# A change to a kernel

A Trainium2 kernel in raw Bass. Each change is traced through the code before it is run; then its result is given, and at the end why.

## The inputs

From the reference program:

~~~python
D_MODEL = 2048
BATCH = 1
SEQ = 256
DEPTH = 1
CTX_LEN = 256
GRID_W = 64
N_DIR = 2
D_MIX = D_MODEL
SSD_WIDTH = D_MIX // 2
GDN_WIDTH = D_MIX - SSD_WIDTH
SSD_HEAD_DIM = 64
SSD_HEADS = SSD_WIDTH // SSD_HEAD_DIM
SSD_GROUPS = 2
SSD_HEADS_PER_GROUP = SSD_HEADS // SSD_GROUPS
SSD_STATE = 128
SSD_CONV_DIM = SSD_WIDTH + 2 * SSD_GROUPS * SSD_STATE
GDN_HEAD_DIM = 128
GDN_HEADS = GDN_WIDTH // GDN_HEAD_DIM
GDN_CONV_DIM = 3 * GDN_WIDTH
CONV_K = 5
CHUNK = 128
EPS = 1e-6
OFF_XBC = D_MIX
OFF_DT = OFF_XBC + SSD_CONV_DIM
OFF_QKV = OFF_DT + N_DIR * SSD_HEADS
OFF_BETA = OFF_QKV + GDN_CONV_DIM
OFF_ALPHA = OFF_BETA + N_DIR * GDN_HEADS
IN_DIM = OFF_ALPHA + N_DIR * GDN_HEADS
DEPTH_2 = 2
ATTN_WIDTH = D_MODEL // 2
CONV_WIDTH = D_MODEL - ATTN_WIDTH
N_HEADS = 8
HEAD_DV = ATTN_WIDTH // N_HEADS
HEAD_DK = HEAD_DV // 2
N_CONV_GROUPS = 8
CONV_K_2 = 3
D_FF = 4 * D_MODEL
NUM_BUCKETS = 32
MAX_DISTANCE = 128
MAX_EXACT = NUM_BUCKETS // 2
Q_BLOCK = 128
NEG = -1e30
def setup_inputs(seed=0):
    out = dict(first_inputs(seed))
    for name, value in second_inputs(seed + 1).items():
        if name != "x":
            out[name + "_2"] = value
    return out
def setup_inputs(seed=0):
    import zlib
    import numpy as np
    out = dict(_drawn_inputs(seed))
    spreads = {}
    factors = {'conv_ssd_b': 4.064,
     'ssd_d': 2.739,
     'gdn_norm_w': 3.864,
     'q_norm_g_2': 7.083,
     'k_norm_g_2': 5.802,
     'lambda_q1_2': 2.673,
     'subln_g_2': 4.763}
    for name, (base, spread) in spreads.items():
        noise = np.random.default_rng([zlib.crc32(name.encode()), seed]).standard_normal(out[name].shape)
        drawn = base * np.exp(spread * noise) if base else spread * noise
        out[name] = jnp.asarray(drawn.astype(out[name].dtype))
    for name, factor in factors.items():
        out[name] = (out[name] * factor).astype(out[name].dtype)
    return out
~~~

## The kernel

This version passes the check below. Parts that the changes do not touch are left out, as marked.

~~~python
import math
import numpy as np
import concourse.bass as bass
from concourse import mybir
from contextlib import ExitStack
F32 = mybir.dt.float32
F32R = mybir.dt.float32r
ACT = mybir.ActivationFunctionType
ALU = mybir.AluOpType
AX = mybir.AxisListType
ds = bass.ds
P = 128
D = 2048
KT = D // P
L = 256
T = 512
C = T // P
ROW = 64
HG = 8
# ... lines 20 to 25 stand in the diff
DK = 64
BUCKETS = 32
# ... lines 28 to 35 stand in the diff
U_WOUT = U_SSD + 2 * TS
# ... lines 37 to 46 stand in the diff
N_CONST = KEEP + (6 + 2 * LEVELS) * P
DIST = 384
# ... lines 49 to 69 left out
    def put(name, k, a):
        at = CONST[name] + k * P
        out[:, at:at + P] = a
# ... lines 73 to 90 left out
def bucket_rows():
# ... lines 92 to 96 left out
    large = exact + (ratio * np.float32(BUCKETS - exact)).astype(np.int32)
# ... lines 98 to 103 stand in the diff
        self.n = c + i * (4 * groups)
        self.raw = c % RAW
        self.turn = c // RAW + i * groups
        self.slot = c % SPL
        self.bank = c % 2
    def ahead(self, k):
        return Unit(self.c + k, self.i, self.groups)
class Chain:
    def __init__(self, eng, sem):
        self.eng, self.sem, self.base, self.n = eng, sem, 0, 0
    def begin(self, i, per, start=0):
        self.before, self.per = self.base + self.n, per
        self.base, self.n = i * per + (self.before - start * per), 0
    def end(self, turns):
        assert self.n == self.per, f"{self.n} counted instructions in a turn, not {self.per}"
        self.base, self.n = self.before + turns * self.per, 0
    def add(self, instruction):
        instruction.then_inc(self.sem, 1)
        self.n += 1
    def wait(self):
        self.eng.wait_ge(self.sem, self.base + self.n)
    def link(self, instruction):
        self.add(instruction)
        self.wait()
def build(nc, stream, x_dram, const_dram, bucket_dram, par_dram, rel_dram, out_dram, scratch):
    ctx = ExitStack()
    with ctx:
        def sem(name):
            return ctx.enter_context(nc.semaphore(name))
        arena = ctx.enter_context(nc.sbuf_tensor("arena", [P, 53200], F32))
        top = {"at": 0}
        def put(name, cols, dt=F32, at=None):
            if at is None:
                at = top["at"]
                top["at"] = at + 4 * cols
            assert at + 4 * cols <= 4 * 53200, (name, at + 4 * cols - 4 * 53200)
            assert at % 32 == 0, (name, at)
            return nc.alloc_sbuf_tensor_at(name, [P, cols], dt, offset=ARENA0 + at)
        ARENA0 = nc.sbuf_base - 4 * 53200
        raw = [put(f"raw{r}", D) for r in range(RAW)]
        w_hi = [put(f"w_hi{s}", D, F32R) for s in range(SPL)]
        w_lo = [put(f"w_lo{s}", D, F32R) for s in range(SPL)]
        a_hi = put("a_hi", KT * T, F32R)
        a_lo = put("a_lo", KT * T, F32R)
        X_RES = top["at"]
# ... lines 149 to 151 left out
        by_dist = put("by_dist", DIST, at=4 * (RAW * D + 2 * SPL * D + 2 * KT * T + 16 + DIST))
        keep = put("keep", KEEP)
# ... lines 154 to 159 stand in the diff
        wk_s = put("wk_s", TS * 80)
        scans = top["at"]
        xr = put("xr", KT * T)
# ... lines 163 to 175 stand in the diff
        top["at"] = scans
        g_pad = [put(f"g_pad{j}", w) for j, w in enumerate((272, 528, 528))]
        g_acc = [put(f"g_acc{j}", w, at=X_RES + 4 * a) for j, (w, a) in enumerate(((264, 0), (520, 264), (520, 784)))]
# ... lines 179 to 204 left out
        s_C = put("s_C", 8 * P)
# ... lines 206 to 211 stand in the diff
        h_lo = put("h_lo", KT * L, F32R)
        mo = put("mo", KT * L, at=shared + 4 * KT * L)
        bias = put("bias", 2 * HEADS * L, at=4 * (RAW * D + 2 * SPL * D + KT * L))
# ... lines 215 to 232 left out
        psum = [ctx.enter_context(nc.psum_tensor(f"bank{k}", [P, 512], F32)) for k in range(8)]
        def K(name, k=0, w=P):
            at = CONST[name] + k * P
            return keep[:, at:at + w] if at < KEEP else masks[:, at - KEEP:at - KEEP + w]
        def par(name, k=0, w=1):
            at = PAR[name][0]
            return pars[:, ds(at + k, w)] if not isinstance(k, int) else pars[:, at + k:at + k + w]
# ... lines 240 to 247 stand in the diff
            vn_mm vn_ready s_mm s_ready o_mm osq_ready oss o_rs head_done bc_pad bc_conv bc_ready b_turned
# ... lines 249 to 254 left out
        S = {n: sem(n) for n in names}
        def split_act(act, u):
            act.wait_ge(raw_ready[u.raw], (u.turn + 1) * 16)
            if u.c >= SPL:
                act.wait_ge(unit_done, u.n - SPL + 1)
            act.copy(w_hi[u.slot][:], raw[u.raw][:]).then_inc(hi_ready, 1)
# ... lines 261 to 277 stand in the diff
            acc = psum[u.bank][:, 0:n]
            first, final = (order[0], order[-1]) if order else (0, KT - 1)
            for k in order or range(*part):
                if comes and k in comes[1]:
                    pe.wait_ge(comes[0], comes[1][k])
                wh, wl = (w[u.slot][:, k * P:(k + 1) * P] for w in (w_hi, w_lo))
                pe.matmul(acc, wh, lo[:, k, 0:n], start=(k == first), stop=False)
                pe.matmul(acc, wl, hi[:, k, 0:n], start=False, stop=False)
                last = pe.matmul(acc, wh, hi[:, k, 0:n], start=False, stop=(k == final))
            if part[1] == KT:
                last.then_inc(unit_done, 1)
        u_hi3, u_lo3 = (a[:].rearrange("p (k t) -> p k t", t=T) for a in (a_hi, a_lo))
        y_hi3, y_lo3 = (a[:, 0:KT * L].rearrange("p (k t) -> p k t", t=L) for a in (a_hi, a_lo))
        h_hi3, h_lo3 = (a[:].rearrange("p (k t) -> p k t", t=L) for a in (h_hi, h_lo))
        def leave(eng, k):
            eng.drain().then_inc(S["left"], 1)
            eng.wait_ge(S["left"], 4 * k)
        def d3(ap, n):
            return ap.rearrange("p (a b) -> p a b", b=n)
# ... lines 297 to 302 left out
        def bc(ap2, n):
            return ap2.unsqueeze(2).broadcast_to([P, ap2.shape[1], n])
# ... lines 305 to 307 left out
        def tiles(eng, g, per, body, own=None):
            if g == 0:
                with eng.Fori(0, 2) as i:
                    if own:
                        own.begin(i, per)
                    for t in range(2):
                        body(i, t, True)
                if own:
                    own.end(2)
            else:
                for t in range(4, TS):
                    body(0, t, t + 1 < TS)
# ... lines 320 to 330 left out
        def _(sp):
# ... lines 332 to 349 stand in the diff
                sp.dma_start(out_dram[q * 512:(q + 1) * 512, :].rearrange("(k p) t -> p k t", p=P),
                             d3(x_res[:, q * 4 * L:(q + 1) * 4 * L], L)).then_inc(S["out_done"], 16)
            sp.wait_ge(S["out_done"], 64)
            sp.wait_ge(S["rel_out"], 32)
        @block.gpsimd
        def _(pool):
            own = Chain(pool, S["pool_own"])
# ... lines 357 to 383 stand in the diff
            with pool.Fori(0, HG) as i:
                pool.wait_ge(S["s_ready"], i * 6 + 1)
                pool.tensor_copy(g_w[:], wk_g[:, ds(i * 48, 48)]).then_inc(S["gw_ready"], 1)
                pool.wait_ge(S["l_ready"], i + 1)
                for level in range(LEVELS):
# ... lines 389 to 392 left out
                    for d in range(2):
                        m = pool.tensor_tensor(d3(g_M[level % 2][:, d * 512:d * 512 + 512], P),
# ... lines 395 to 408 stand in the diff
            for e in range(1 + 2 * LAYERS):
# ... lines 410 to 414 left out
                src, ready, at = (mo, S["mo_ready"], 0) if e == 0 else (x_res, S["sx_upd"], (e - 1) * KT)
# ... lines 416 to 435 left out
        def _(pe):
# ... lines 437 to 447 left out
            pe.wait_ge(S["ld_par"], 32)
# ... lines 449 to 486 stand in the diff
                        unit_mm(pe, Unit(U_GDN + 4 + j, i), u_hi3, u_lo3, T if j in (1, 2) else L, part=(k0, k1))
# ... lines 488 to 531 left out
                for step in range(4):
# ... lines 533 to 549 left out
                    for d in range(2):
# ... lines 551 to 554 left out
                        if step < 3:
                            mm(psum[2 + d][:, 0:P], g_ke[:, b * P:(b + 1) * P], v, start=True, stop=True).then_inc(S["s_mm"], 1)
                        if step >= 2:
                            a = d * 2 + c
                            m = mm(psum[4][:, c * P:(c + 1) * P], v, g_A[:, a * P:(a + 1) * P],
                                   start=False, stop=(step == 3), skip_group_check=True)
                m.then_inc(S["o_mm"], 1)
# ... lines 562 to 573 stand in the diff
            unit_mm(pe, Unit(U_SSD + 1), u_hi3, u_lo3, L)
# ... lines 575 to 581 left out
            for g in range(2):
                def tile(i, t, more):
# ... lines 584 to 598 left out
# ... lines 599 to 604 stand in the diff
                        for c in range(2):
                            o = psum[7][e * 64:e * 64 + 64, c * P:(c + 1) * P]
                            for d in range(2):
# ... lines 608 to 611 left out
                                m = mm(o, s_H[:, s:s + 64], s_C[:, b * P:(b + 1) * P], start=False, stop=(d == 1),
                                       skip_group_check=True)
                    m.then_inc(S["y_mm"], 1)
                tiles(pe, g, 0, tile)
                pe.wait_ge(S["grp_sq"], g + 1)
# ... lines 617 to 623 stand in the diff
            pe.wait_ge(S["turned_ready"], 16)
            for k in range(8):
                if k >= 6:
                    pe.wait_ge(S["flip_read"], k - 5)
                mm(psum[2 + k % 6][:], K("flip"), turned[:, k * 512:(k + 1) * 512], start=True, stop=True).then_inc(S["flip_mm"], 1)
# ... lines 629 to 707 left out
        def _(act):
            own = Chain(act, S["act_own"])
            f = act.activation
            def root(out, in_, tmp, scale, last, bias=None):
                own.link(f(tmp, in_, ACT.Ln, bias=EPS_C, scale=scale))
# ... lines 713 to 761 stand in the diff
                bank = psum[v.bank]
                m = act.copy(rows4(g_pad[j][:, 2:PADW]), d3(bank[:, 0:L], ROW))
                if j:
                    m = act.copy(g_pad[j][:, PADW:PADW + L], bank[:, L:T])
                m.then_inc(S["pad_ready"], 1)
                split_act(act, v.ahead(2))
# ... lines 768 to 774 left out
            def head(i, more):
# ... lines 776 to 819 left out
                f(g_X[:, 0:L], psum[4][:, 0:L], ACT.Square).then_inc(S["osq_ready"], 1)
# ... lines 821 to 828 stand in the diff
            act.preload_act_table_set(LOG_EXP)
            with act.Fori(0, HG - 1) as i:
                own.begin(i, 3)
# ... lines 832 to 838 stand in the diff
                act.wait_ge(unit_done, u.n + 1)
# ... lines 840 to 873 left out
            for g in range(2):
                def tile(i, t, more):
# ... lines 876 to 878 left out
                    f(s_C[:, T:2 * T], psum[4][:], ACT.Exp).then_inc(S["s_exp"], 1)
# ... lines 880 to 883 left out
# ... lines 884 to 890 stand in the diff
            act.dma_start(d3(x_res[:], L), x_dram[:, 0:L].rearrange("(k p) t -> p k t", p=P)).then_inc(S["x_loaded"], 16)
            def projected4(i):
                for j in range(4):
                    u = Unit(U_WOUT + j, i)
                    act.wait_ge(unit_done, u.n + 1)
                    act.copy(mo[:, ds(i * (4 * L) + j * L, L)], psum[u.bank][:, 0:L]).then_inc(S["mo_ready"], 1)
# ... lines 897 to 921 left out
            for l in range(LAYERS):
# ... lines 923 to 987 left out
                for kind, q in MLP_ORDER:
                    def turn_(i, j):
                        u = Unit(c + j, i)
                        if kind == "up":
                            at = (l * FQ + q) * KT + j + 1
                            act.wait_ge(unit_done, u.n + 1)
                            f(hbuf[:, (j % 2) * L:(j % 2) * L + L], psum[u.bank][:, 0:L], ACT.Relu).then_inc(S["relu_ready"], 1)
                            split_act(act, u.ahead(2))
# ... lines 996 to 1004 stand in the diff
            own = Chain(dve, S["dve_own"])
            tt, ts, stt = dve.tensor_tensor, dve.tensor_scalar, dve.scalar_tensor_tensor
            def conv(pad, acc, n, weight):
                own.link(ts(acc[:, 0:n], pad[:, 0:n], weight(0), None, ALU.mult))
                for k in range(1, TAPS):
                    m = stt(acc[:, 0:n], pad[:, k:k + n], weight(k), acc[:, 0:n], ALU.mult, ALU.add)
# ... lines 1011 to 1042 stand in the diff
            dve.wait_ge(S["sm_soft"], 1)
# ... lines 1044 to 1049 stand in the diff
                b = d3(psum[3][:, d * 192:d * 192 + 192], 48)
                dve.tensor_copy(cum3[:, :, d * 16:d * 16 + 16], b[:, :, d * 16:d * 16 + 16])
# ... lines 1052 to 1057 stand in the diff
                return wk_g[:].rearrange("p (h k d c) -> p h k d c", k=6, d=2, c=C)[:, :, kind]
# ... lines 1059 to 1064 left out
            for d in range(2):
# ... lines 1066 to 1068 left out
                tt(head_cols(3)[:, :, d], by_head(tm3[:, :, 64:80])[:, :, d], by_head(exp3[:, :, 32:48])[:, :, d], ALU.mult)
# ... lines 1070 to 1090 stand in the diff
                for d in range(2):
# ... lines 1092 to 1150 left out
                dve.wait_ge(S["o_rs"], i + 1)
# ... lines 1152 to 1166 stand in the diff
                dve.wait_ge(S["bc_pad"], j + 1)
                if j:
                    dve.wait_ge(S["bc_ready"], j)
                conv(s_pad, s_acc, 520 if j < 2 else 262,
                     lambda k: par("conv_ssd", (8 + j) * TAPS + k)).then_inc(S["bc_conv"], 1)
            def conv_tile(i, t):
# ... lines 1173 to 1178 stand in the diff
            for g in range(2):
                def tile(i, t, more):
# ... lines 1181 to 1191 left out
# ... lines 1192 to 1197 stand in the diff
                    for d in range(2):
# ... lines 1199 to 1221 left out
                    dve.wait_ge(S["y_mm"], i * 2 + (t + 1))
# ... lines 1223 to 1234 stand in the diff
                tt(a_lo[:, x], x_res[:, x], a_hi[:, x], ALU.subtract).then_inc(S["y_ready"], 1)
            lam = d3(par("lam", 0, LAYERS * 4 * DK), DK)
            own.link(tt(d3(b_s[:, 0:4 * DK], DK), lam[:, 0:8:2], lam[:, 1:8:2], ALU.mult))
            dve.tensor_reduce(small[:, 16:20], d3(b_s[:, 0:4 * DK], DK), AX.X, ALU.add).then_inc(S["lam_d"], 1)
# ... lines 1239 to 1265 left out
                def low(g):
                    dve.wait_ge(S["h_hi_ready"], e * 8 + g + 1)
                    tt(h_lo[:, g * T:(g + 1) * T], hbuf[:, (g % 2) * T:(g % 2) * T + T], h_hi[:, g * T:(g + 1) * T],
                       ALU.subtract).then_inc(S["h_ready2"], 1)
# ... lines 1270 to 1279 left out
            for l in range(LAYERS):
# ... lines 1281 to 1345 left out
                def add_to_x(i, c, j, signal):
                    u = Unit(c + j, i)
                    dve.wait_ge(unit_done, u.n + 1)
                    x = x_res[:, ds(i * (4 * L) + j * L, L)]
# ... lines 1350 to 1356 stand in the diff
# ... lines 1357 to 1360 left out
                for kind, q in MLP_ORDER:
                    def turn_(i, j):
                        if kind == "up":
# ... lines 1364 to 1367 left out
                            tt(a_lo[:, tile], hbuf[:, (2 + j % 2) * L:(3 + j % 2) * L], a_hi[:, tile], ALU.subtract
# ... lines 1369 to 1375 stand in the diff
def run(eng, turn, last):
    with eng.Fori(0, 3 if last else 4) as i:
        for j in range(4):
            turn(i, j)
    if last:
        for j in range(4):
            turn(3, j)
# ... lines 1383 to 1385 left out
def kernel(**inputs):
# ... lines 1387 to 1397 left out
    z, x, bc = columns(w_in[:, 0:2048]), columns(w_in[:, xbc:xbc + 1024]), columns(w_in[:, xbc + 1024:dt])
# ... lines 1399 to 1413 left out
    stream = np.concatenate(parts)
# ... lines 1415 to 1418 left out
    def par(name, v):
        at, w = PAR[name]
        assert v.shape == (P, w), (name, v.shape)
        pars[:, at:at + w] = v
# ... lines 1423 to 1456 left out
    scratch = [nc.dram_tensor("by_distance", (2 * HEADS, DIST), F32, kind="Internal").ap(),
               nc.dram_tensor("bias_table", (P, 2 * HEADS * L), F32, kind="Internal").ap()]
# ... lines 1459 to 1461 left out
~~~

## The check

Each version is built for the chip and then run in the instruction-level simulator with its race detector on. The run must end, and the outputs must be finite and agree with the reference within bounds. A version can fail by a data race, a semaphore race, a deadlock, NaN or inf, wrong values, a read of memory that it has not written, or a refusal by the build. The simulator fills memory that was never written with NaN and refuses most reads of bytes that still belong to an earlier tile.

## Change 1, to the kernel above

~~~diff
--- before.py
+++ after.py
@@ -20,6 +20,7 @@
 TS = 8
 TAPS = 5
 EPS = 1e-6
+SMALL_AT = 7776
 BIG = 1e30
 LEVELS = 7
 HEADS = 8
@@ -28,8 +29,9 @@
 LAYERS = 2
 LOG_EXP = "natural_log_exp_and_others"
 FQ = 4
+N_GATE = 16
 U_ADA = 0
-U_SMALL = 48
+U_SMALL = 48 - N_GATE
 U_GDN = U_SMALL + 1
 U_BC = U_GDN + 4 * HG
 U_SSD = U_BC + 4
@@ -37,10 +39,12 @@
 U_LAYER = U_WOUT + KT
 N_IN2 = 6 * HEADS
 N_LAYER = N_IN2 + KT + 2 * FQ * KT
-N_UNITS = U_LAYER + LAYERS * N_LAYER
+N_SEQ = U_LAYER + LAYERS * N_LAYER
+N_UNITS = N_SEQ + N_GATE
 RAW = 4
 SPL = 2
-EARLY = 8
+PAIRS = 4
+GATE_ROW = 32
 CONST = {"ident": 0, "ones": P, "flip": 2 * P, "blk": 3 * P, "sel": 4 * P}
 KEEP = 4 * P + 8
 CONST.update({"tri": KEEP, "pos": KEEP + 2 * P, "neg": KEEP + 4 * P, "level": KEEP + 6 * P})
@@ -98,6 +102,12 @@
     bucket = np.where(n < exact, n, np.minimum(large, BUCKETS - 1))
     bucket = np.where(dist < 0, BUCKETS, bucket)
     return (np.arange(BUCKETS + 1)[:, None] == bucket[None, :]).astype(np.float32)
+def ada_group(g):
+    return g // 2 + (4 if g % 2 == 0 else 0)
+def stream_row(n):
+    if not isinstance(n, int):
+        return n + N_GATE
+    return ada_group(n // 4) * 4 + n % 4 if n < U_SMALL else n + N_GATE
 class Unit:
     def __init__(self, c, i=0, groups=1):
         self.c, self.i, self.groups = c, i, groups
@@ -154,6 +164,7 @@
         pars = put("pars", (N_PAR + 7) // 8 * 8)
         mods = put("mods", 96)
         cols = put("cols", 8)
+        cs = put("cs", 2 * KT)
         shared = top["at"]
         masks = put("masks", N_CONST - KEEP)
         wk_g = put("wk_g", HG * 48)
@@ -163,13 +174,12 @@
         xsq = put("xsq", 2 * T)
         rs1 = put("rs1", T)
         ln1 = put("ln1", T)
-        mrow = put("mrow", 512)
-        cs = put("cs", 2 * KT)
+        mrow = [put(f"mrow{k}", 512, at=X_RES + 4 * (1536 + 512 * k)) for k in range(2)]
         c4 = put("c4", 4 * KT, F32R)
         coef = put("coef", 2 * KT)
-        top["at"] = scans
-        sm = put("sm", T)
-        sm_e = put("sm_e", T)
+        sm = put("sm", T, at=X_RES + 4 * 3072)
+        sm_e = put("sm_e", T, at=X_RES + 4 * 3584)
+        top["at"] = scans + 4 * SMALL_AT
         tm = put("tm", C * P)
         gcum, gtot, gend, gexp, gdec = (put(n, C * 48) for n in ("gcum", "gtot", "gend", "gexp", "gdec"))
         gmul = put("gmul", 8)
@@ -206,6 +216,8 @@
         s_H = put("s_H", 6 * P)
         s_y = put("s_y", L)
         s_r = put("s_r", L)
+        gate_raw = [put("gate_raw0", 1024, at=shared + 4 * 6 * P), put("gate_raw1", 1024)]
+        gate_acc = put("gate_acc", 512, at=shared + 4 * (6 * P + 1024))
         top["at"] = shared
         h_hi = put("h_hi", KT * L, F32R)
         turned = put("turned", KT * L, at=shared)
@@ -240,8 +252,11 @@
         IDENT, ONES = K("ident"), K("ones")
         EPS_C, QS_C, ONE_C, ZERO_C = (cols[:, k:k + 1] for k in range(4))
         raw_ready = [sem(f"raw_ready{r}") for r in range(RAW)]
+        ld_x = [sem(f"ld_x{r}") for r in range(4)]
+        gate_in = [sem(f"gate_in{r}") for r in range(2)]
         hi_ready, lo_ready, unit_done = sem("hi_ready"), sem("lo_ready"), sem("unit_done")
-        names = """ld_par ld_x ld_masks ld_rel half_hi cols_set c_silu c_ready sq1 x_sq x_sq_used ss1 rs1_ready xr_ready
+        names = """ld_par ld_masks ld_rel cols_set c_silu c_ready sq0 sq0_used x_sq x_sq_used ss1 rs1_ready coef_set shift_set
+            gate_used gate_mm
             mrow_ready ada_cols u_f32 u_hi u_ready sm_lin sm_soft sm_mul sm_beta sm_turned tm_ready sm_sums
             sm_cum sm_exp left pads_set pad_ready conv_done gw_ready g_rows g_ss sq_ready gr_ready kn_ready gram
             dpre dexp tok_used l_ready aq_ready m_ready x_mm xp_ready first_ut uu_mm ut_ready nw_mm nw_ready
@@ -261,17 +276,6 @@
         def split_dve(dve, u):
             dve.wait_ge(hi_ready, u.n + 1)
             dve.tensor_tensor(w_lo[u.slot][:], raw[u.raw][:], w_hi[u.slot][:], ALU.subtract).then_inc(lo_ready, 1)
-        def split_act_halves(act, u):
-            act.wait_ge(raw_ready[u.raw], (u.turn + 1) * 16)
-            if u.c >= SPL:
-                act.wait_ge(unit_done, u.n - SPL + 1)
-            act.copy(w_hi[u.slot][:, 0:D // 2], raw[u.raw][:, 0:D // 2]).then_inc(S["half_hi"], 1)
-            act.copy(w_hi[u.slot][:, D // 2:D], raw[u.raw][:, D // 2:D]).then_inc(hi_ready, 1)
-        def split_dve_halves(dve, u):
-            for half, ready in ((slice(0, D // 2), S["half_hi"]), (slice(D // 2, D), hi_ready)):
-                dve.wait_ge(ready, u.n + 1)
-                m = dve.tensor_tensor(w_lo[u.slot][:, half], raw[u.raw][:, half], w_hi[u.slot][:, half], ALU.subtract)
-            m.then_inc(lo_ready, 1)
         def unit_mm(pe, u, hi, lo, n, comes=None, order=None, part=(0, KT)):
             if part[0] == 0:
                 pe.wait_ge(lo_ready, u.n + 1)
@@ -332,18 +336,18 @@
             def load(n, r, wait):
                 if wait is not None:
                     sp.wait_ge(lo_ready, wait)
-                sp.dma_start(raw[r][:], stream[ds(n, 1) if not isinstance(n, int) else slice(n, n + 1)]
+                at = stream_row(n)
+                sp.dma_start(raw[r][:], stream[ds(at, 1) if not isinstance(at, int) else slice(at, at + 1)]
                              .rearrange("a p m -> p (a m)")).then_inc(raw_ready[r], 16)
-            for n in range(RAW):
-                load(n, n, None)
-            for r in range(RAW):
-                load(RAW + r, r, r + 1)
+            for r in range(4):
                 sp.dma_start(d3(xr[:, r * 4 * T:(r + 1) * 4 * T], T),
-                             x_dram[r * 512:(r + 1) * 512, :].rearrange("(k p) t -> p k t", p=P)).then_inc(S["ld_x"], 16)
-            with sp.Fori(2, N_UNITS // RAW) as i:
+                             x_dram[r * 512:(r + 1) * 512, :].rearrange("(k p) t -> p k t", p=P)).then_inc(ld_x[r], 16)
+            for n in range(U_SMALL + RAW):
+                load(n, n % RAW, n - RAW + 1 if n >= RAW else None)
+            with sp.Fori(U_SMALL // RAW + 1, N_SEQ // RAW) as i:
                 for r in range(RAW):
                     load(i * RAW + r, r, i * RAW + (r - RAW + 1))
-            for n in range(N_UNITS // RAW * RAW, N_UNITS):
+            for n in range(N_SEQ // RAW * RAW, N_SEQ):
                 load(n, n % RAW, n - RAW + 1)
             for q in range(4):
                 sp.wait_ge(S["x_final"], 4 * (q + 1))
@@ -357,27 +361,14 @@
             pool.dma_start(relb[0:BUCKETS, :], rel_dram).then_inc(S["ld_rel"], 16)
             pool.dma_start(onehot[0:BUCKETS + 1, :], bucket_dram).then_inc(S["ld_rel"], 16)
             pool.memset(relb[BUCKETS:BUCKETS + 1, :], -BIG).then_inc(S["rel_set"], 1)
-            pool.dma_start(masks[:], const_dram[:, KEEP:N_CONST]).then_inc(S["ld_masks"], 16)
             pool.wait_ge(S["rel_set"], 1)
             pool.memset(EPS_C, EPS)
             pool.memset(QS_C, -0.5 * math.log(HG * 16))
             pool.memset(ONE_C, 1.0)
             pool.memset(ZERO_C, 0.0).then_inc(S["cols_set"], 1)
-            own.add(pool.memset(xsq[:, T:2 * T], 0.0))
-            pool.wait_ge(S["ld_x"], 64)
-            with pool.Fori(0, KT) as i:
-                own.begin(i, 2)
-                x = xr[:, ds(i * T, T)]
-                own.link(pool.tensor_tensor(xsq[:, 0:T], x, x, ALU.mult))
-                own.link(pool.tensor_tensor(xsq[:, T:2 * T], xsq[:, T:2 * T], xsq[:, 0:T], ALU.add))
-            own.end(KT)
-            pool.tensor_copy(xsq[:, 0:T], xsq[:, T:2 * T]).then_inc(S["sq1"], 1)
-            pool.wait_ge(S["rs1_ready"], 1)
-            with pool.Fori(0, KT) as i:
-                x = xr[:, ds(i * T, T)]
-                pool.tensor_tensor(x, x, rs1[:], ALU.mult).then_inc(S["xr_ready"], 1)
-            leave(pool, 1)
-            leave(pool, 2)
+            pool.wait_ge(S["ss1"], 1)
+            pool.dma_start(masks[:], const_dram[:, KEEP:N_CONST]).then_inc(S["ld_masks"], 16)
+            pool.wait_ge(S["u_ready"], KT)
             for j in range(3):
                 last = pool.memset(g_pad[j][:], 0.0)
             last.then_inc(S["pads_set"], 1)
@@ -395,14 +386,23 @@
                                                d3(g_L[:, d * 512:d * 512 + 512], P),
                                                over(K("level", d * LEVELS + level), 4), ALU.mult)
                     m.then_inc(S["m_ready"], 1)
-            leave(pool, 3)
+            leave(pool, 1)
             pool.memset(s_pad[:], 0.0).then_inc(S["pads_set"], 1)
+            def gate_load(i, t, h):
+                row = i * 4 + (GATE_ROW + t * 2 + h // 2)
+                src = stream[ds(row, 1) if not isinstance(row, int) else slice(row, row + 1), :,
+                             (h % 2) * 1024:(h % 2 + 1) * 1024]
+                pool.dma_start(gate_raw[h % 2][:], src.rearrange("a p m -> p (a m)")).then_inc(gate_in[h % 2], 16)
             for g in range(2):
                 def columns_of(i, t, more):
                     pool.wait_ge(S["h_ready"], i * 2 + (t + 1))
                     pool.tensor_copy(s_w[:], wk_s[:, ds(i * 160 + t * 80, 80)]).then_inc(S["sw_ready"], 1)
+                    for h in range(4):
+                        if not (isinstance(i, int) and t < 4) and not (t == 0 and h < 2):
+                            pool.wait_ge(S["gate_used"], i * 8 + (t * 4 + h - 1))
+                        gate_load(i, t, h)
                 tiles(pool, g, 0, columns_of)
-            leave(pool, 4)
+            leave(pool, 2)
             pool.wait_ge(S["rel_out"], 16)
             pool.dma_start(d3(turned[:], L), bass.AP(scratch[0].tensor, 0, [[1, P], [DIST, 2 * HEADS], [1, L]])
                            ).then_inc(S["turned_ready"], 16)
@@ -449,38 +449,48 @@
             pe.wait_ge(S["ld_rel"], 32)
             pe.wait_ge(S["rel_set"], 1)
             mm(psum[5][0:16, 0:DIST], relb[0:BUCKETS + 1, :], onehot[0:BUCKETS + 1, :], start=True, stop=True).then_inc(S["rel_mm"], 1)
+            for k in range(KT):
+                pe.wait_ge(S["sq0"], k + 1)
+                m = mm(psum[4][:], ONES, xsq[:, (k % 2) * T:(k % 2 + 1) * T], start=(k == 0), stop=(k == KT - 1))
+                m.then_inc(S["sq0_used" if k < KT - 1 else "ss1"], 1)
             pe.wait_ge(S["c_ready"], 1)
-            def modulation(i):
+            def to_columns(g):
+                pe.wait_ge(S["mrow_ready"], g + 1)
+                if g >= 2:
+                    pe.wait_ge(S["shift_set" if g % 2 else "coef_set"], g // 2)
+                for j in range(4):
+                    at = ada_group(g) * 8 + j * 2
+                    m = mm(psum[3 + 2 * (g % 2)][:, at:at + 2], mrow[g % 2][0:4, j * P:(j + 1) * P], K("sel", 0, 2)[0:4, :],
+                           start=True, stop=True)
+                m.then_inc(S["ada_cols"], 1)
+            for g in range(2 * PAIRS):
                 for q in range(4):
-                    u = Unit(q, i)
+                    u = Unit(4 * g + q)
                     for w, ready in ((w_hi, hi_ready), (w_lo, lo_ready)):
                         pe.wait_ge(ready, u.n + 1)
                         for k in range(4):
-                            m = mm(psum[2][0:4, :], c4[:, (q * 4 + k) * 4:(q * 4 + k) * 4 + 4], w[u.slot][:, k * 512:(k + 1) * 512],
+                            m = mm(psum[6 + g % 2][0:4, :], c4[:, (q * 4 + k) * 4:(q * 4 + k) * 4 + 4],
+                                   w[u.slot][:, k * 512:(k + 1) * 512],
                                    start=(q + k == 0 and w is w_hi), stop=(q * 4 + k == 15 and w is w_lo))
                     m.then_inc(unit_done, 1)
-                pe.wait_ge(S["mrow_ready"], i + 1)
-                for j in range(4):
-                    m = mm(psum[3][:, ds(i * 8 + j * 2, 2)], mrow[0:4, j * P:(j + 1) * P], K("sel", 0, 2)[0:4, :],
-                           start=True, stop=True)
-                m.then_inc(S["ada_cols"], 1)
-            with pe.Fori(0, EARLY) as i:
-                modulation(i)
-            pe.wait_ge(S["sq1"], 1)
-            mm(psum[4][:], ONES, xsq[:, 0:T], start=True, stop=True).then_inc(S["ss1"], 1)
-            with pe.Fori(EARLY, 12) as i:
-                modulation(i)
+                    if q == 2 and g:
+                        to_columns(g - 1)
+            to_columns(2 * PAIRS - 1)
+            def first_unit(j):
+                unit_mm(pe, Unit(U_GDN + j), u_hi3, u_lo3, T if j in (1, 2) else L)
             unit_mm(pe, Unit(U_SMALL), u_hi3, u_lo3, T, comes=(S["u_ready"], {k: k + 1 for k in range(KT)}))
-            leave(pe, 1)
+            first_unit(0)
             pe.wait_ge(S["sm_beta"], 1)
             turn(2, [sm_e[:, c * P:(c + 1) * P] for c in range(C)]).then_inc(S["sm_turned"], 1)
+            first_unit(1)
             pe.wait_ge(S["tm_ready"], 1)
             pe.wait_ge(S["ld_masks"], 16)
             log = d3(tm[:], P)[:, :, 0:48]
             for d in range(2):
                 mm(d3(psum[3][:, d * 192:d * 192 + 192], 48), K("tri", d), log, start=True, stop=True)
             mm(d3(psum[4][:, 0:192], 48), ONES, log, start=True, stop=True).then_inc(S["sm_sums"], 1)
-            leave(pe, 2)
+            first_unit(2)
+            first_unit(3)
             def head(i, more):
                 def ahead(j, k0, k1):
                     if more:
@@ -562,12 +572,10 @@
                 pe.wait_ge(S["osq_ready"], i + 1)
                 mm(psum[5][:, 0:L], ONES, g_X[:, 0:L], start=True, stop=True).then_inc(S["oss"], 1)
                 ahead(3, 14, KT)
-            for j in range(4):
-                unit_mm(pe, Unit(U_GDN + j), u_hi3, u_lo3, T if j in (1, 2) else L)
             with pe.Fori(0, HG - 1) as i:
                 head(i, True)
             head(HG - 1, False)
-            leave(pe, 3)
+            leave(pe, 1)
             for j in range(4):
                 unit_mm(pe, Unit(U_BC + j), u_hi3, u_lo3, T if j < 2 else L)
             unit_mm(pe, Unit(U_SSD), u_hi3, u_lo3, T)
@@ -599,6 +607,13 @@
                     m.then_inc(S["st_mm"], 1)
                     if more:
                         unit_mm(pe, nxt.ahead(1), u_hi3, u_lo3, L)
+                    if t % 2:
+                        pe.wait_ge(S["gate_used"], i * 8 + (t * 4 + 4))
+                        for j in range(4):
+                            at = L + 4 * (t // 2) + j
+                            m = mm(psum[7][:, ds(i * 4 + at, 1)] if not isinstance(i, int) else psum[7][:, at:at + 1],
+                                   gate_acc[:, j * P:(j + 1) * P], ONES[:, 0:1], start=True, stop=True, skip_group_check=True)
+                        m.then_inc(S["gate_mm"], 1)
                     pe.wait_ge(S["s_mc_ready"], i * 2 + (t + 1))
                     pe.wait_ge(S["h_ready"], i * 2 + (t + 2))
                     for e in range(2):
@@ -617,7 +632,7 @@
                 for k in range(4):
                     m = mm(psum[7][:, 0:L], ONES, s_M[:, k * L:(k + 1) * L], start=(k == 0), stop=(k == 3))
                 m.then_inc(S["grp_ss"], 1)
-            leave(pe, 4)
+            leave(pe, 2)
             quarters = (S["y_ready"], {4 * q: q + 1 for q in range(4)})
             for j in range(4):
                 unit_mm(pe, Unit(U_WOUT + j), y_hi3, y_lo3, L, None if j else quarters)
@@ -713,49 +728,6 @@
                 f(out, tmp, ACT.Exp, bias=ZERO_C if bias is None else bias, scale=-0.5).then_inc(S[last], 1)
             act.dma_start(keep[:], const_dram[:, 0:KEEP]).then_inc(S["ld_par"], 16)
             act.dma_start(pars[:, 0:N_PAR], par_dram).then_inc(S["ld_par"], 16)
-            act.wait_ge(S["ld_par"], 32)
-            act.wait_ge(S["cols_set"], 1)
-            own.link(f(cs[:], par("c", 0, 2 * KT), ACT.Silu))
-            act.copy(d3(c4[:], 4)[:, :, 0:2], d3(cs[:], 2)).then_inc(S["c_silu"], 1)
-            split_act_halves(act, Unit(0))
-            split_act_halves(act, Unit(1))
-            act.preload_act_table_set(LOG_EXP)
-            act.wait_ge(S["rel_copy"], 1)
-            act.dma_start(scratch[0], by_dist[0:16, :]).then_inc(S["rel_out"], 16)
-            def modulation(i):
-                for q in range(4):
-                    u = Unit(q, i)
-                    act.wait_ge(unit_done, u.n + 1)
-                    if q == 3:
-                        act.copy(mrow[0:4, :], psum[2][0:4, :]).then_inc(S["mrow_ready"], 1)
-                    split_act_halves(act, u.ahead(2))
-            with act.Fori(0, EARLY) as i:
-                modulation(i)
-            act.wait_ge(S["ss1"], 1)
-            root(rs1[:], psum[4][:], ln1[:], 1.0 / D, "rs1_ready")
-            with act.Fori(EARLY, 12) as i:
-                modulation(i)
-            for k in range(KT):
-                act.wait_ge(S["u_f32"], k + 1)
-                act.copy(a_hi[:, k * T:(k + 1) * T], xr[:, k * T:(k + 1) * T]).then_inc(S["u_hi"], 1)
-            leave(act, 1)
-            act.wait_ge(S["sm_lin"], 1)
-            own.link(f(sm_e[:], sm[:], ACT.Abs))
-            own.link(f(sm_e[:], sm_e[:], ACT.Exp, scale=-1.0))
-            f(gmul[:, 0:1], par("a_log"), ACT.Exp)
-            f(sm_e[:], sm_e[:], ACT.Ln, bias=ONE_C).then_inc(S["sm_soft"], 1)
-            split_act(act, Unit(U_SMALL + 2))
-            act.wait_ge(S["sm_mul"], 1)
-            f(sm_e[64:96, :], sm[64:96, :], ACT.Exp, scale=-1.0).then_inc(S["sm_beta"], 1)
-            act.wait_ge(S["sm_turned"], 1)
-            act.copy(tm[:], psum[2][:]).then_inc(S["tm_ready"], 1)
-            act.wait_ge(S["sm_cum"], 1)
-            f(gexp[:], gcum[:], ACT.Exp)
-            f(gdec[:], gtot[:], ACT.Exp)
-            f(gend[:], gend[:], ACT.Exp).then_inc(S["sm_exp"], 1)
-            leave(act, 2)
-            act.wait_ge(S["pads_set"], 1)
-            act.wait_ge(S["rel_out"], 16)
             def padded(u, j):
                 v = u.ahead(j)
                 act.wait_ge(unit_done, v.n + 1)
@@ -821,8 +793,61 @@
                 act.preload_act_table_set(LOG_EXP)
                 act.wait_ge(S["oss"], i + 1)
                 root(g_M[0][:, L:2 * L], psum[5][:, 0:L], g_M[0][:, 0:L], 1.0 / P, "o_rs")
-            for j in range(3):
-                padded(Unit(U_GDN), j)
+            act.wait_ge(S["cols_set"], 1)
+            for k in range(KT):
+                if k % 4 == 0:
+                    act.wait_ge(ld_x[k // 4], 16)
+                if k >= 2:
+                    act.wait_ge(S["sq0_used"], k - 1)
+                f(xsq[:, (k % 2) * T:(k % 2 + 1) * T], xr[:, k * T:(k + 1) * T], ACT.Square).then_inc(S["sq0"], 1)
+            act.wait_ge(S["ld_par"], 32)
+            own.link(f(cs[:], par("c", 0, 2 * KT), ACT.Silu))
+            act.copy(d3(c4[:], 4)[:, :, 0:2], d3(cs[:], 2)).then_inc(S["c_silu"], 1)
+            split_act(act, Unit(0))
+            split_act(act, Unit(1))
+            act.preload_act_table_set(LOG_EXP)
+            act.wait_ge(S["ss1"], 1)
+            root(rs1[:], psum[4][:], ln1[:], 1.0 / D, "rs1_ready")
+            act.wait_ge(S["rel_copy"], 1)
+            act.dma_start(scratch[0], by_dist[0:16, :]).then_inc(S["rel_out"], 16)
+            def modulation_row(g):
+                act.wait_ge(unit_done, 4 * g + 4)
+                act.copy(mrow[g % 2][0:4, :], psum[6 + g % 2][0:4, :]).then_inc(S["mrow_ready"], 1)
+            def high(k):
+                act.wait_ge(S["u_f32"], k + 1)
+                act.wait_ge(S["shift_set"], k // 4 + 1)
+                for v in range(2):
+                    x = slice(k * T + v * L, k * T + (v + 1) * L)
+                    m = f(a_hi[:, x], xr[:, x], ACT.Identity, bias=mods[:, 2 * k + v:2 * k + v + 1])
+                m.then_inc(S["u_hi"], 1)
+            for n in range(2, U_SMALL + 2):
+                split_act(act, Unit(n))
+                if n % 4 == 1 and n > 4:
+                    modulation_row(n // 4 - 1)
+                k = (n - 12) // 8 * 4 + n % 4
+                if n >= 12 and n % 8 >= 4:
+                    high(k)
+            for k in range(KT - 4, KT):
+                high(k)
+            act.wait_ge(S["sm_lin"], 1)
+            split_act(act, Unit(U_SMALL + 2))
+            own.link(f(sm_e[:], sm[:], ACT.Abs))
+            own.link(f(sm_e[:], sm_e[:], ACT.Exp, scale=-1.0))
+            f(gmul[:, 0:1], par("a_log"), ACT.Exp)
+            f(sm_e[:], sm_e[:], ACT.Ln, bias=ONE_C).then_inc(S["sm_soft"], 1)
+            act.wait_ge(S["sm_mul"], 1)
+            f(sm_e[64:96, :], sm[64:96, :], ACT.Exp, scale=-1.0).then_inc(S["sm_beta"], 1)
+            act.wait_ge(S["pads_set"], 1)
+            act.wait_ge(S["rel_out"], 16)
+            padded(Unit(U_GDN), 0)
+            act.wait_ge(S["sm_turned"], 1)
+            act.copy(tm[:], psum[2][:]).then_inc(S["tm_ready"], 1)
+            padded(Unit(U_GDN), 1)
+            act.wait_ge(S["sm_cum"], 1)
+            f(gexp[:], gcum[:], ACT.Exp)
+            f(gdec[:], gtot[:], ACT.Exp)
+            f(gend[:], gend[:], ACT.Exp).then_inc(S["sm_exp"], 1)
+            padded(Unit(U_GDN), 2)
             for j in range(3):
                 m = silu(0, 0, j)
             own.link(m)
@@ -832,7 +857,7 @@
                 head(i, True)
             own.end(HG - 1)
             head(HG - 1, False)
-            leave(act, 3)
+            leave(act, 1)
             act.wait_ge(S["pads_set"], 2)
             for j in range(4):
                 u = Unit(U_BC + j)
@@ -884,7 +909,7 @@
                 f(s_M[:], x_res[:, g * 4 * L:(g + 1) * 4 * L], ACT.Square).then_inc(S["grp_sq"], 1)
                 act.wait_ge(S["grp_ss"], g + 1)
                 root(s_y[:], psum[7][:, 0:L], s_r[:], 1.0 / 512, "grp_rs")
-            leave(act, 4)
+            leave(act, 2)
             for q in range(4):
                 act.copy(a_hi[:, q * 1024:(q + 1) * 1024], x_res[:, q * 1024:(q + 1) * 1024]).then_inc(S["y_hi"], 1)
             act.wait_ge(S["y_ready"], 4)
@@ -996,9 +1021,9 @@
                             act.wait_ge(S["sq_relu"], i * 4 + at)
                             tile = i * (4 * L) + ((q % 2) * KT + j) * L
                             act.copy(a_hi[:, ds(tile, L)], hbuf[:, (2 + j % 2) * L:(3 + j % 2) * L]).then_inc(S["hi_relu"], 1)
-                        elif not isinstance(i, int) or u.c + i * 4 + 2 < N_UNITS:
+                        elif not isinstance(i, int) or u.c + i * 4 + 2 < N_SEQ:
                             split_act(act, u.ahead(2))
-                    run(act, turn_, c + KT == N_UNITS)
+                    run(act, turn_, c + KT == N_SEQ)
                     c += KT
         @block.vector
         def _(dve):
@@ -1011,32 +1036,56 @@
                     if k < TAPS - 1:
                         own.link(m)
                 return m
+            def conv_head(i, h, j):
+                dve.wait_ge(S["pad_ready"], i * 3 + (h * 3 + j + 1))
+                conv(g_pad[j], g_acc[j], 520 if j else 262,
+                     lambda k: par("conv_gdn", i * TAPS + ((j * HG + h) * TAPS + k))).then_inc(S["conv_done"], 1)
             dve.wait_ge(S["c_silu"], 1)
             tt(d3(c4[:], 4)[:, :, 2:4], d3(cs[:], 2), d3(c4[:], 4)[:, :, 0:2], ALU.subtract).then_inc(S["c_ready"], 1)
             dve.wait_ge(S["rel_mm"], 1)
             dve.tensor_copy(by_dist[0:16, :], psum[5][0:16, 0:DIST]).then_inc(S["rel_copy"], 1)
-            split_dve_halves(dve, Unit(0))
-            split_dve_halves(dve, Unit(1))
-            with dve.Fori(0, 12) as i:
-                for q in range(4):
-                    split_dve_halves(dve, Unit(q + 2, i))
-            dve.wait_ge(S["ada_cols"], 12)
-            dve.wait_ge(S["xr_ready"], KT)
-            own.link(tt(d3(mods[:], 2), d3(psum[3][:, 0:96], 2), bc(par("b_ada", 0, 48), 2), ALU.add))
-            own.link(stt(d3(coef[:], 2), d3(mods[:, 32:64], 2), 1.0, bc(par("pre", 0, KT), 2), ALU.add, ALU.mult))
+            split_dve(dve, Unit(0))
+            split_dve(dve, Unit(1))
+            def coefs(p):
+                dve.wait_ge(S["ada_cols"], 2 * p + 1)
+                x = slice(32 + 8 * p, 40 + 8 * p)
+                tt(d3(mods[:, x], 2), d3(psum[3][:, x], 2), bc(par("b_ada", 16 + 4 * p, 4), 2), ALU.add).then_inc(S["coef_set"], 1)
+                dve.wait_ge(S["coef_set"], p + 1)
+                own.link(stt(d3(coef[:, 8 * p:8 * p + 8], 2), d3(mods[:, x], 2), 1.0, bc(par("pre", 4 * p, 4), 2),
+                             ALU.add, ALU.mult))
+            def shifts(p):
+                dve.wait_ge(S["ada_cols"], 2 * p + 2)
+                x = slice(8 * p, 8 * p + 8)
+                tt(d3(mods[:, x], 2), d3(psum[5][:, x], 2), bc(par("b_ada", 4 * p, 4), 2), ALU.add).then_inc(S["shift_set"], 1)
+                dve.wait_ge(S["shift_set"], p + 1)
+            def scaled(k):
+                for v in range(2):
+                    x = xr[:, k * T + v * L:k * T + (v + 1) * L]
+                    m = stt(x, x, coef[:, 2 * k + v:2 * k + v + 1], rs1[:, v * L:(v + 1) * L], ALU.mult, ALU.mult)
+                m.then_inc(S["u_f32"], 1)
             def low(k):
                 dve.wait_ge(S["u_hi"], k + 1)
-                tt(a_lo[:, k * T:(k + 1) * T], xr[:, k * T:(k + 1) * T], a_hi[:, k * T:(k + 1) * T],
-                   ALU.subtract).then_inc(S["u_ready"], 1)
-            for k in range(KT):
                 for v in range(2):
-                    x = xr[:, k * T + v * L:k * T + (v + 1) * L]
-                    m = ts(x, x, coef[:, 2 * k + v:2 * k + v + 1], mods[:, 2 * k + v:2 * k + v + 1], ALU.mult, ALU.add)
-                m.then_inc(S["u_f32"], 1)
-                if k:
-                    low(k - 1)
-            low(KT - 1)
-            leave(dve, 1)
+                    x = slice(k * T + v * L, k * T + (v + 1) * L)
+                    m = stt(a_lo[:, x], xr[:, x], mods[:, 2 * k + v:2 * k + v + 1], a_hi[:, x], ALU.add, ALU.subtract)
+                m.then_inc(S["u_ready"], 1)
+            for n in range(2, U_SMALL + 2):
+                split_dve(dve, Unit(n))
+                if n == 7:
+                    dve.wait_ge(S["rs1_ready"], 1)
+                if n % 8 == 7:
+                    coefs(n // 8)
+                if n % 8 == 3 and n > 8:
+                    shifts(n // 8 - 1)
+                if n >= 8 and n % 8 < 4 and n < U_SMALL:
+                    scaled((n // 8 - 1) * 4 + n % 8)
+                if n >= 13 and (n - 13) % 8 < 4 and n < U_SMALL:
+                    low((n - 13) // 8 * 4 + (n - 13) % 8)
+            for k in range(KT - 4, KT):
+                scaled(k)
+            shifts(PAIRS - 1)
+            for k in range(KT - 4, KT):
+                low(k)
             dve.wait_ge(unit_done, U_SMALL + 1)
             ts(sm[:], psum[0][:], par("sign"), par("dt_bias"), ALU.mult, ALU.add).then_inc(S["sm_lin"], 1)
             split_dve(dve, Unit(U_SMALL + 2))
@@ -1044,6 +1093,9 @@
             own.add(stt(sm[:], sm[:], 0.0, sm_e[:], ALU.max, ALU.add))
             own.link(tt(gmul[:, 1:2], gmul[:, 0:1], par("mul"), ALU.mult))
             ts(sm_e[:], sm[:], gmul[:, 1:2], None, ALU.mult).then_inc(S["sm_mul"], 1)
+            dve.wait_ge(S["ld_masks"], 16)
+            split_dve(dve, Unit(U_GDN + 2))
+            conv_head(0, 0, 0)
             dve.wait_ge(S["sm_sums"], 1)
             cum3, tot3, end3, exp3, dec3 = (d3(a[:], 48) for a in (gcum, gtot, gend, gexp, gdec))
             for d in range(2):
@@ -1052,6 +1104,8 @@
                 own.add(dve.tensor_copy(cum3[:, :, 32 + d * 8:40 + d * 8], b[:, :, 32 + d * 8:40 + d * 8]))
             own.link(dve.tensor_copy(gtot[:], psum[4][:, 0:192]))
             tt(gend[:], gtot[:], gcum[:], ALU.subtract).then_inc(S["sm_cum"], 1)
+            split_dve(dve, Unit(U_GDN + 3))
+            conv_head(0, 0, 1)
             dve.wait_ge(S["sm_exp"], 1)
             tm3 = d3(tm[:], P)
             def head_cols(kind, k=0):
@@ -1070,21 +1124,15 @@
                 for kind, a in ((0, tm3[:, :, 0:32]), (1, cum3[:, :, 0:32]), (2, tm3[:, :, 96:128]), (4, dec3[:, :, 0:32])):
                     dve.tensor_copy(tile_cols(kind, d), by_tile(a, d))
                 tt(tile_cols(3, d), by_tile(tm3[:, :, 96:128], d), by_tile(end3[:, :, 0:32], d), ALU.mult)
-            leave(dve, 2)
             dve.memset(g_S[:, 0:P], 0.0).then_inc(S["head_done"], 1)
             dve.memset(g_S[:, P:2 * P], 0.0).then_inc(S["tile_done"], 1)
             dve.memset(g_vn[:, 0:P], 0.0).then_inc(S["s_ready"], 1)
             dve.memset(g_vn[:, P:2 * P], 0.0).then_inc(S["h_ready"], 1)
-            dve.wait_ge(S["ld_masks"], 16)
             def col(kind, d, c):
                 k = kind * 8 + d * 4 + c
                 return g_w[:, k:k + 1]
             def cols4(kind, d):
                 return g_w[:, kind * 8 + d * 4:kind * 8 + d * 4 + 4]
-            def conv_head(i, h, j):
-                dve.wait_ge(S["pad_ready"], i * 3 + (h * 3 + j + 1))
-                conv(g_pad[j], g_acc[j], 520 if j else 262,
-                     lambda k: par("conv_gdn", i * TAPS + ((j * HG + h) * TAPS + k))).then_inc(S["conv_done"], 1)
             def head(i, more):
                 u = Unit(U_GDN, i)
                 dve.wait_ge(S["g_rows"], i + 1)
@@ -1152,15 +1200,14 @@
                 own.link(stt(g_vn[:], psum[4][:, 0:L], par("gdn_norm"), g_M[0][:, L:2 * L], ALU.mult, ALU.mult))
                 z = x_res[:, ds(i * L + HG * L, L)]
                 tt(z, z, g_vn[:], ALU.mult).then_inc(S["head_done"], 1)
-            for j in range(3):
-                split_dve(dve, Unit(U_GDN + j + 2))
-                conv_head(0, 0, j)
+            split_dve(dve, Unit(U_GDN + 4))
+            conv_head(0, 0, 2)
             with dve.Fori(0, HG - 1) as i:
                 own.begin(i, 13)
                 head(i, True)
             own.end(HG - 1)
             head(HG - 1, False)
-            leave(dve, 3)
+            leave(dve, 1)
             dve.wait_ge(S["pads_set"], 2)
             for j in range(4):
                 split_dve(dve, Unit(U_BC + j + 2))
@@ -1173,6 +1220,20 @@
                 dve.wait_ge(S["sx_pad"], i * 2 + (t + 1))
                 conv(s_pad, s_acc, 520, lambda k: par("conv_ssd", i * (2 * TAPS) + (t * TAPS + k))).then_inc(S["sx_conv"], 1)
                 split_dve(dve, Unit(U_SSD + 2 * t + 2, i))
+            def gate_sums(i, t):
+                for h in range(4):
+                    dve.wait_ge(gate_in[h % 2], i * 64 + 16 * (2 * t + h // 2 + 1))
+                    for k in range(2):
+                        kt = (t % 2) * 8 + h * 2 + k
+                        w, c = gate_raw[h % 2][:, k * 512:(k + 1) * 512], cs[:, 2 * kt:2 * kt + 1]
+                        if kt == 0:
+                            m = ts(gate_acc[:], w, c, None, ALU.mult)
+                        else:
+                            m = stt(gate_acc[:], w, c, gate_acc[:], ALU.mult, ALU.add)
+                        if k == 0:
+                            own.link(m)
+                    m.then_inc(S["gate_used"], 1)
+                    dve.wait_ge(S["gate_used"], i * 8 + (4 * t + h + 1))
             dve.wait_ge(S["bc_ready"], 4)
             conv_tile(0, 0)
             dve.wait_ge(S["bc_tok"], 1)
@@ -1192,6 +1253,7 @@
                     for d in range(2):
                         m = tt(d3(s_de[:, d * T:(d + 1) * T], 64), d3(psum[2][:], 64), bc(s_w[:, 48 + d * 8:56 + d * 8], 64), ALU.mult)
                     m.then_inc(S["s_de_ready"], 1)
+                    gate_sums(i, t)
                     for d in range(2):
                         tt(d3(s_dt[:, d * L:(d + 1) * L], 64), d3(psum[2][:, 0:L], 64), bc(s_w[:, 32 + d * 8:36 + d * 8], 64), ALU.mult)
                     dve.wait_ge(S["st_mm"], i * 2 + (t + 1))
@@ -1223,12 +1285,14 @@
                     own.link(stt(s_y[:], s_x[t % 2][:, 0:L], par("skip", i * 2 + t), psum[7][:, 0:L], ALU.mult, ALU.add))
                     z = x_res[:, ds(i * (2 * L) + t * L, L)]
                     tt(z, z, s_y[:], ALU.mult).then_inc(S["tile_done"], 1)
-                tiles(dve, g, 2 * 11, tile, own)
+                tiles(dve, g, 2 * 15, tile, own)
                 dve.wait_ge(S["grp_rs"], g + 1)
                 for k in range(4):
                     x = x_res[:, (g * 4 + k) * L:(g * 4 + k + 1) * L]
                     stt(x, x, par("ssd_norm", g * 4 + k), s_y[:], ALU.mult, ALU.mult)
-            leave(dve, 4)
+            dve.wait_ge(S["gate_mm"], 4)
+            tt(mods[:, 64:96:2], psum[7][:, L:L + KT], par("b_ada", 32, KT), ALU.add)
+            leave(dve, 2)
             for q in range(4):
                 dve.wait_ge(S["y_hi"], q + 1)
                 x = slice(q * 1024, (q + 1) * 1024)
@@ -1350,7 +1414,7 @@
                     m = tt(x, x, psum[u.bank][:, 0:L], ALU.add)
                     if signal:
                         m.then_inc(S[signal], 1)
-                    if not isinstance(i, int) or u.c + i * 4 + 2 < N_UNITS:
+                    if not isinstance(i, int) or u.c + i * 4 + 2 < N_SEQ:
                         split_dve(dve, u.ahead(2))
                 with dve.Fori(0, KT // 4) as i:
                     for j in range(4):
@@ -1369,7 +1433,7 @@
                                ).then_inc(S["mlp_ready"], 1)
                         else:
                             add_to_x(i, c, j, None if q < 3 else "sx_upd" if l + 1 < LAYERS else "x_final")
-                    run(dve, turn_, c + KT == N_UNITS)
+                    run(dve, turn_, c + KT == N_SEQ)
                     c += KT
 def lam_init(l):
     return 0.8 - 0.6 * math.exp(-0.3 * l)
~~~

### Trace

1. The diff, hunk by hunk.
- Constants: `U_SMALL` goes from 48 to 32. Sixteen gate units leave the sequence, `N_SEQ` = 485, and `stream_row` maps unit to row.
- SBUF: `cs` moves, `mrow` becomes two, `sm`/`sm_e` go to `X_RES`, `tm`..`gmul` go to `scans + 4*7776`, and `gate_raw`/`gate_acc` are new.
- Semaphores: `ld_x[4]`, `gate_in[2]`, `sq0`, `sq0_used`, `coef_set`, `shift_set`, `gate_used`, `gate_mm`.
- The half splits are removed. SP loads `xr` first, then units.
- Pool: the square sum and the rs1 product are removed, masks load later, gate loads are added, and leaves are renumbered.
- PE: ones-matmuls into bank 4, modulation in banks 6/7, columns in banks 3/5, `first_unit`, and gate matmuls in bank 7.
- ACT: squares, `high`, rows, and small work between `padded` calls.
- DVE: `coefs`, `shifts`, `scaled`, `low`, `gate_sums`, and the gate add into `mods`.

2. Stream rows. Group g=0 gives `ada_group` 4, so rows 16..19 (scale); g=1 gives group 0, rows 0..3 (shift); g=7 gives group 3. Units 32 and up use row n+16, so unit 32 reads row 48. Gate rows are 32..47. The SP loop starts at 32//4+1 = 9, unit 36, after `range(36)`; it ends at 121*4 = 484, and the tail loads unit 484. Every unit is loaded once.

3. Squares. `xsq` slot k%2 is rewritten at k after `sq0_used >= k-1`, the count reached when matmul k-2 completes. At k=2 that is 1; at k=15 it is 14, and `sq0_used` reaches 15. Matmul 15 raises `ss1` instead. ACT reads bank 4 only after `ss1`. Both sides agree.

4. Modulation rows. ACT's `modulation_row(g)` runs at n=5 (g=0), 9, ..., 33 (g=7), after `unit_done >= 4g+4`. PE's `to_columns(g-1)` runs after q=2 of group g. Could group g+2 overwrite bank 6+g%2 before ACT copied it? PE passed `mrow_ready >= g+1` inside group g+1, so no. Could ACT overwrite `mrow[g%2]` early? Row g+2 waits for `unit_done` of a later group, and the Trainium skill's TensorEngine page states that matmuls complete in program order; closed.

5. Columns. Even g writes bank 3 at 32+8p, read by `coefs(p)`; odd g writes bank 5 at 8p, read by `shifts(p)`. PE waits on `coef_set`/`shift_set >= g//2` before returning to a bank. Bank 5 earlier held the `rel_mm` result; DVE copies it before its first `split_dve`, and PE's unit 0 waits for that split.

6. Do the ACT and DVE loops block each other? `coefs(0)` at n=7 needs `to_columns(0)`, after unit 6. `shifts(0)` at n=11 needs `to_columns(1)`, after unit 10. `high(0)` at n=12 needs `shift_set` 1 and `u_f32` 1, both raised by n=11. `low(0)` at n=13 needs `u_hi` 1. `coefs(3)` at n=31 needs `to_columns(6)`, after unit 30. The order itself makes no cycle.

7. Which k does each helper receive? The loops are `range(2, U_SMALL + 2)`, n = 2..33.
- `scaled`: n=8..11 give k 0..3; n=16..19 give 4..7; n=24..27 give 8..11. The tail gives 12..15. Sixteen calls.
- `high`: n=12..15 give 0..3; 20..23 give 4..7; 28..31 give 8..11. The tail gives 12..15. Sixteen calls.
- `low`: the guard is `n >= 13 and (n - 13) % 8 < 4 and n < U_SMALL`. n=13..16 give 0..3; 21..24 give 4..7; 29, 30, 31 give 8, 9, 10. At n=32, (32-13)%8 = 3 and k would be 11, but `n < U_SMALL` is 32 < 32, false. At n=33 the remainder is 4. The tail `range(KT - 4, KT)` gives 12..15.
So `low(11)` is never issued. Fifteen calls.

8. Does another line supply it? In the printed code `u_ready` is raised only inside `low`, so its final value is 15. PE runs `unit_mm(pe, Unit(U_SMALL), ..., comes=(S["u_ready"], {k: k + 1 for k in range(KT)}))`. At k=11 it waits for 12, which `low(12)` supplies, so PE reads `lo[:, 11]`, an unwritten tile of `a_lo`. At k=15 it waits for 16, which never comes. Pool's `pool.wait_ge(S["u_ready"], KT)` also waits for 16.

9. What follows? Unit 32 never raises `unit_done`. DVE stops at `dve.wait_ge(unit_done, U_SMALL + 1)` and ACT at `sm_lin`. SP stops on `lo_ready`: splits 0..33 leave it at 34, and unit 38 wants 35. All engines stand still. The NaN-filled a_lo tile enters bank 0 earlier, but its reader on DVE is behind the blocked wait, so it reaches no output.

10. Remaining places, briefly. `gate_sums` adds four links a tile, and 11+4 = 15 matches `2 * 15`. In `gate_load` the loop skips the wait at t=0, h<2; at i=1 `h_ready >= 3` stands in, if that increment follows tile 1's sums on DVE (the line is left out). `gate_in` thresholds advance 64 per i, two loads per slot and tile. `gate_acc` is rewritten after `y_mm`, which follows the gate matmul on PE. The gate matmuls' `start=True` clears bits in bank 7 before the output groups of that tile open; data in columns 256..271 stays.

11. Banks of the first units: 33 is bank 1, 34 bank 0, 35 bank 1, 36 bank 0. Unit 34 follows `sm_beta`, after DVE read bank 0; unit 35 needs the split ACT makes after copying bank 1. `tm` over xr tile 15 and `xsq` is written after `sm_lin`, after their last readers. Whether later head tiles avoid 7776..9256 rests on lines left out.

12. Weighing. The missing `low(11)` is certain on every schedule. It has two effects: a matmul over a never-written tile, whose NaN stays in an unread accumulator, and a count that stops at 15 under two waits for 16. If the simulator objects to the matmul's operand itself, the unwritten read would be reported sooner; otherwise the run stops with every engine waiting. The forecast is a deadlock, with the unwritten read as the alternative.

Verdict before the run: it deadlocks (chance of passing: 3 in 100).

### Result

The version read memory that it had not written, or went out of bounds.

~~~text
RuntimeError: Attempt to read data for sbuf tensor a_lo_58 (id: 16) accessed memory that's uninitialized
~~~

## Trying a fix

Steps 7 and 8 found it: `low(11)` is never issued. The message's `a_lo_58` is the tensor `a_lo`, whose tile 11 unit 32's matmul reads unwritten. A repair can supply that call at n=32; its guard alone is too narrow, since `high` and `scaled` are complete.

~~~diff
--- before.py
+++ after.py
@@ -1080,5 +1080,5 @@
                 if n >= 8 and n % 8 < 4 and n < U_SMALL:
                     scaled((n // 8 - 1) * 4 + n % 8)
-                if n >= 13 and (n - 13) % 8 < 4 and n < U_SMALL:
+                if n >= 13 and (n - 13) % 8 < 4:
                     low((n - 13) // 8 * 4 + (n - 13) % 8)
             for k in range(KT - 4, KT):
~~~

At n=32 the guard now gives `low(11)`, and n=33 stays out with remainder 4, so `u_ready` reaches 16 in tile order. The new wait, `u_hi` for 12, is met by `high(11)` at n=31 on ACT, which needs only `scaled(11)` and `shifts(2)` from n=27; no cycle arises. The run now reaches the heads and the gate sums for the first time, where overlaps resting on left-out lines could still hide a second fault. Chance of passing: 77 in 100.

The patched version passed the check.

The pass confirms that the missing `low(11)` was the fault and that the added wait closes no cycle; it proves nothing for a chip, on which the patched version was not run. The forecast's "needs only `scaled(11)` and `shifts(2)`" is too narrow: `high(11)` also stands behind `split_act(31)`, which waits for `unit_done` 30. The patch cures the fault, gives up no part of the change and adds no wait beyond the one inside `low`. The other helpers' guards need no mending.

## Why change 1 failed

The rule that decides comes from the printed check, which fails "a read of memory that it has not written", whatever becomes of the result. `u_ready` only counts, so the twelfth call, `low(12)`, meets PE's wait for 12. Before the change, `low(k - 1)` inside the loop and `low(KT - 1)` after it ran for every k.

A chip would be harmed too (not run): the matmul would use stale bytes, and PE and Pool would then wait for 16 on a count that ends at 15.

The trace in hindsight. Steps 7 and 8 reached the cause. Step 9 went wrong: it dismissed the NaN-filled tile because it "reaches no output". That assumed that an unwritten read counts only through its result, while the printed check lists the read as a failure in itself.

Step 12 named this possibility but still ranked the deadlock first. PE's program order would have settled it: the k = 11 matmul comes before the k = 15 wait for 16, which is the first PE wait that cannot be met.

The second effect, the count ending at 15, is sound arithmetic, though the failing run ended before PE came to its wait for 16, so it does not show that stop. The patched version does not have it, because sixteen `low` calls raise `u_ready` to 16.

To carry over. When per-tile calls are spread over a software-pipelined loop with offset guards and a tail, list the index each call receives. If one other than the last is skipped under a plain counter, a later tile's increment admits the consumer to the unwritten tile, and that read comes before the wait that the short count can never meet.
